# A change to a kernel

A Trainium2 kernel in raw Bass. Each change is traced through the code before it is run; then its result is given, and at the end why.

## The inputs

From the reference program:

~~~python
D_MODEL = 1024
BATCH = 1
SEQ = 512
DEPTH = 1
CTX_LEN = 256
GRID_W = 64
NORM_EPS = 1e-6
A_GROUPS = 8
A_WIDTH = 1024
A_GW = A_WIDTH // A_GROUPS
A_CHUNK = 128
B_HEADS = 8
B_HEAD_DIM = 128
B_WIDTH = B_HEADS * B_HEAD_DIM
B_CHUNK = 64
SHORT_CONV = 3
D_FF = 2816
FFN_CONV = 3
OFF_K = 0
OFF_V = OFF_K + B_WIDTH
OFF_BA = OFF_V + B_WIDTH
OFF_Q = OFF_BA + 4 * B_HEADS
OFF_Z = OFF_Q + B_WIDTH
OFF_U = OFF_Z + B_WIDTH
OFF_AV = OFF_U + A_WIDTH
OFF_GA = OFF_AV + A_WIDTH
OFF_GB = OFF_GA + D_MODEL
IN_COLS = OFF_GB + D_MODEL
STATE_COLS = OFF_Q
_first_inputs = first_inputs
_narrow_inputs = first_inputs
DEPTH_2 = 2
HEAD_DIM = 64
NA_HEADS = 8
NA_WIDTH = NA_HEADS * HEAD_DIM
WIN_R = 8
WIN_C = 16
GQA_Q_HEADS = 8
GQA_KV_HEADS = 2
GQA_GROUP = GQA_Q_HEADS // GQA_KV_HEADS
GQA_WIDTH = GQA_Q_HEADS * HEAD_DIM
GQA_KV_WIDTH = GQA_KV_HEADS * HEAD_DIM
Q_BLOCK = 128
ROPE_THETA = 10000.0
ROT_AXIS = HEAD_DIM // 2
EPS = 1e-6
KV_COLS = 2 * NA_WIDTH + 2 * GQA_KV_WIDTH
def setup_inputs(seed=0):
    out = dict(first_inputs(seed))
    for name, value in second_inputs(seed + 1).items():
        if name != "x":
            out[name + "_2"] = value
    return out
def setup_inputs(seed=0):
    import zlib
    import numpy as np
    out = dict(_drawn_inputs(seed))
    spreads = {}
    factors = {'ctx_2': 8.0,
     'b_ada_2': 8.0,
     'norm_g_2': 8.0,
     'q_norm_a_2': 8.0,
     'k_norm_a_2': 8.0,
     'q_norm_b_2': 8.0,
     'k_norm_b_2': 8.0,
     'rpb_2': 8.0}
    for name, (base, spread) in spreads.items():
        noise = np.random.default_rng([zlib.crc32(name.encode()), seed]).standard_normal(out[name].shape)
        drawn = base * np.exp(spread * noise) if base else spread * noise
        out[name] = jnp.asarray(drawn.astype(out[name].dtype))
    for name, factor in factors.items():
        out[name] = (out[name] * factor).astype(out[name].dtype)
    return out
~~~

## The kernel

This version passes the check below. Parts that the changes do not touch are left out, as marked.

~~~python
from contextlib import ExitStack
import concourse.bass as bass
import numpy as np
from concourse import mybir
F32 = mybir.dt.float32
ACT = mybir.ActivationFunctionType
ALU = mybir.AluOpType
AX_X = mybir.AxisListType.X
P = 128
D = 1024
KT = D // P
SEQ, CTX = 512, 256
TOK = SEQ + CTX
# ... lines 14 to 19 left out
FT = FF // P
# ... lines 21 to 35 left out
START = {"G": 2, "u": 4, "xo": 4, "xd": 4, "b2_z": 4, "b2_xo": 8}
STREAMED = (0, 1, 2, 4)
SUMS = {0: KT + 1, 1: 2 * KT + 2, 2: 3 * KT + 5, 4: 4 * KT + 6}
# ... lines 39 to 63 left out
def down_at(p, c):
    return N_UP + 3 * p + c
MOD_RING = 4
B_GATE1, B_NORM2, B_ADA, B_ALL = 0, 8, 32, 80
VEC = {}
_n = 0
for _name, _w in (("cond", 16), ("cond2", 16), ("norm1", 8), ("norm2", 8), ("final", 8), ("b_mod", 48),
                  ("b_ada", 48), ("norm_2", 16), ("conv", 72), ("onorm", 1), ("fconv", 66), ("fbias", 22),
# ... lines 72 to 87 left out
def build(nc, a_stream, a_vecs, a_ident, a_con1, a_con2, a_x, a_ctx, a_ctx2, a_wba, a_lnrows, a_ws, a_bs, a_bias,
          a_mods, a_conds, a_out):
    ctx = ExitStack()
    with ctx:
# ... lines 92 to 95 left out
        def s(name):
            if name not in sems:
                sems[name] = ctx.enter_context(nc.semaphore(name))
            return sems[name]
# ... lines 100 to 121 left out
        X = keep.take(KT, TOK)
        H = keep.take(KT, TOK)
        modT = keep.take(48, 2)
        adaT = keep.take(48, 2)
        gmod = keep.take(KT, 2)
# ... lines 127 to 129 left out
        sqb = keep.take(2, TOK)
# ... lines 131 to 193 left out
        HT = fp.take(4, 4, HALF)
        WS = fp.take(4, 4 * P)
# ... lines 196 to 203 left out
        plain_sum = xp.take(SEQ)
        thirds = [*(arena[:, cf_at + n * 3 * HALF:cf_at + (n + 1) * 3 * HALF] for n in range(2)),
                  joins[:, 8 * HALF:11 * HALF], rest]
        GT = [[HT[:, n] for n in range(4)],
              [H[:, 4 * j:4 * j + 4, HALF * c:HALF * c + HALF] for j in range(2) for c in range(2)],
              [thirds[n].rearrange("p (k c) -> p k c", k=3) for n in (0, 1, 2, 3)]]
        plain_root = sqb[:, 0, 0:SEQ]
        ctx_sq = flat2(mring)[:, 0:KT * CTX].rearrange("p (k n) -> p k n", k=KT)
# ... lines 212 to 242 left out
        def vec(name, j=0, n=1):
            return vecs[:, VEC[name] + j:VEC[name] + j + n]
# ... lines 245 to 281 left out
        def biased(p, q):
# ... lines 283 to 312 left out
        def _(sp):
# ... lines 314 to 320 left out
            sp.dma_start(a_out, X[:, :, 0:SEQ]).then_inc(s("stored"), 16)
# ... lines 322 to 329 left out
        def _(pe):
# ... lines 331 to 343 left out
            def norm_sums(n, banks, wide):
                if n in STREAMED:
                    pe.wait_ge(s("sqsum"), SUMS[n])
                    m = mm(psum[:, banks[0], 0:SEQ], ones, sqb[:, 1, 0:SEQ])
                    if wide:
                        m = mm(psum[:, banks[1], 0:CTX], ones, sqb[:, 1, SEQ:TOK])
                    m.then_inc(s("nsum"), 1)
            def ctx_norm_sum(count):
                pe.wait_ge(s("sqsum"), count)
                mm(psum[:, 1, 0:CTX], ones, sqb[:, 1, SEQ:TOK]).then_inc(s("nsum"), 1)
# ... lines 354 to 370 left out
            def seven_products(n, banks, w1, w2, sums, kt, b, bt, input_sums, before=None, ready=None, second=None):
                x, y, z = banks
                a11, a12 = w1[:, 0:kt * P], w1[:, kt * P:2 * kt * P]
                part(x, a11, b[0][0], kt, True, False, ready).then_inc(s("seven"), 1)
                if before is not None:
                    before()
                    pe.wait_ge(s("join"), 3 * n - 1)
                pe.wait_ge(s(input_sums[0]), input_sums[1])
                pe.wait_ge(s("wsum"), 4 * n + 1)
                part(z, sums[:, 0], bt[0], kt, True, False).then_inc(s("seven"), 1)
                part(y, a12, b[1][0], kt, True, True, None if ready is None else (ready[0], ready[1] + kt))\
                    .then_inc(s("seven"), 1)
                if second is not None:
                    second()
                pe.wait_ge(s("wsum"), 4 * n + 2)
# ... lines 386 to 388 left out
                part(x, sums[:, 1], bt[1], kt, False, False).then_inc(s("seven"), 1)
                pe.wait_ge(s("wsum"), 4 * n + 3)
                pe.wait_ge(s("snap"), 3 * n + 2)
                part(z, sums[:, 3], b[1][1], kt, False, True).then_inc(s("seven"), 1)
                pe.wait_ge(s("wsum"), 4 * n + 4)
                pe.wait_ge(s("snap"), 3 * n + 3)
                part(x, sums[:, 2], bt[2], kt, False, False).then_inc(s("seven"), 1)
            def last_product(n, x, w2, kt, bt, slots, input_sums=None):
                if input_sums is not None:
                    pe.wait_ge(s("hsum"), input_sums)
                pe.wait_ge(s("join"), 3 * n + 3)
                part(x, w2[:, kt * P:2 * kt * P], bt[3], kt, False, True).then_inc(s("used"), slots)
# ... lines 401 to 472 left out
            for i in range(HEADS):
# ... lines 474 to 503 left out
                for l in range(LEVELS):
# ... lines 505 to 516 left out
                    if l == 0:
                        if i:
                            steps(T_HEAD + 2, range(KT - 1, KT), 6, 7, i)
                        continue
# ... lines 521 to 572 left out
                for n in range(CH):
                    if n:
                        for d in range(2):
                            c = walk(d)[n]
                            pe.wait_ge(s("S"), 10 * i + 2 * (n - 1) + d + 1)
                            mm(psum[:, 2 + 2 * d, 0:P], kT[:, coff(c):coff(c) + P], S[:, d, n, :]).then_inc(s("X"), 1)
# ... lines 579 to 650 left out
            def half_sum(h):
                pe.wait_ge(s("sqsum"), SUMS[1] + h)
                mm(psum[:, 4 + h, 0:CTX], ones, sqb[:, 1, halves[h]]).then_inc(s("nsum"), 1)
            for j in range(KT):
                pe.wait_ge(s("xo"), j - 3 + 4)
                if j < KT - 1:
                    product(T_OUT + j, MG, 4 + j % 4, None, ready=None if j else ("mg", FREE))
                    continue
# ... lines 659 to 678 left out
            def up_pair(n, x, t, i=None, before=True):
# ... lines 680 to 682 left out
                seven_products(n, (4 + x, 6, 7), weights(pe, t, i, 4), weights(pe, t + 1, i, 4), WS, 4, H4, HTq,
# ... lines 684 to 687 left out
                for j in range(2):
                    up_pair(2 * i + 1 + j, 1 - j, T_UP + 4 + 2 * j, i)
            last_product(N_UP - 1, 4, weights(pe, T_UP + 2 * FT - 1), 4, HTq, 2)
            for p in range(4):
                d = 4 * (p % 2)
                if p == 1:
                    pe.wait_ge(s("G"), FT + 2)
                elif p >= 2:
                    pe.wait_ge(s("xd"), 2 * (p - 1) + 4)
                if p == 2:
                    pe.wait_ge(s("nln"), ROOTS["2c"])
                at = {n: psum[:, d + b, HALF * c:HALF * c + HALF]
                      for n, b, c in ((1, 0, 0), (2, 0, 1), (3, 1, 0), (5, 1, 1), (6, 2, 0), (4, 2, 1), (7, 3, 0))}
                for c, kt in enumerate(DOWN_K):
                    n, t = down_at(p, c), T_DOWN + 6 * p + 2 * c
                    w1, w2 = weights(pe, t), weights(pe, t + 1)
                    Gq = quarters(down_rows(c), kt, HALF)
                    def add_part(to, w, moving):
                        for k in range(kt):
                            m = mm(at[to], w[:, k * P:(k + 1) * P], moving[:, k, :], to in (1, 3, 6, 7) and not c and not k,
                                   c == 2 and k == kt - 1)
                        return m
                    if c == 2:
                        pe.wait_ge(s("G"), FT + 2)
                    add_part(1, w1[:, 0:kt * P], Gq[0][0]).then_inc(s("seven"), 1)
                    add_part(2, w1[:, kt * P:2 * kt * P], Gq[1][0]).then_inc(s("seven"), 1)
                    pe.wait_ge(s("wsum"), 4 * n + 3)
                    add_part(3, WS[:, 3], Gq[1][1]).then_inc(s("seven"), 1)
# ... lines 716 to 723 stand in the diff
                    add_part(4, w2[:, kt * P:2 * kt * P], GT[c][3]).then_inc(s("used"), 2)
                    if p == 1 and c == 1:
                        pe.wait_ge(s("xd"), 2 + 4)
                        ctx_norm_sum(SUMS[2] - KT)
            def attention(l):
                us, g = units(l), unit_base(l)
                def scores(u):
                    p, q, b = us[u]
                    if (p, q, b) == (PAIRS, 0, 0):
                        pe.wait_ge(s("b2_rd"), 10 * l + 10)
                    free = u - 2 if p < PAIRS else u - 1
                    if free > 0:
                        pe.wait_ge(s("at_ptx"), tx_before(l, free))
                        pe.wait_ge(s("at_ptc"), g + free)
                    out = score_banks(l, u)
                    def part(a, at, to, lo, hi):
                        K = KA[half(a), p, lo:hi] if p < PAIRS else KB[half(a), lo:hi]
                        return mm(out[:, to:to + hi - lo], ATT[half(a), p, at:at + P], K)
                    if q:
                        for b2 in range(CC):
                            for a in range(2):
                                m = part(a, SEQ + b2 * P, SEQ * a + CTX * b2, SEQ, TOK)
                                if b2:
                                    m.then_inc(s("at_sc"), 1)
                    elif p < PAIRS:
                        for a in range(2):
                            part(a, b * P, SEQ * a, NEAR_AT[b], NEAR_AT[b] + NEAR)
                        for a in range(2):
                            part(a, b * P, SEQ * a + NEAR, SEQ, TOK).then_inc(s("at_sc"), 1)
                    else:
                        part(0, b * P, 0, 0, SEQ)
                        part(1, b * P, SEQ + CTX, SEQ, TOK).then_inc(s("at_s1c"), 1)
                        part(1, b * P, 2 * SEQ, 0, SEQ).then_inc(s("at_sc"), 1)
# ... lines 757 to 772 left out
                def values(u):
                    p, q, b = us[u]
                    near = biased(p, q)
# ... lines 776 to 819 left out
            for l in range(2):
# ... lines 821 to 832 left out
                for k in range(KT):
                    m = near_values(k, range(XC, CH), NORMED["4c" if l else "2c"])
                    if k == 2:
                        pe.wait_ge(s("sqsum"), SUMS[4] + 1 if l else SUMS[2])
                        mm(psum[:, 0, :], ones, sqb[:, 1, 0:SEQ]).then_inc(s("nsum"), 1)
# ... lines 838 to 858 left out
                if l == 0:
                    pe.wait_ge(s("sq"), PRODUCTS[2] + 2 * KT)
                    mm(psum[:, 0, :], ones, plain_sum).then_inc(s("nsum"), 1)
# ... lines 862 to 885 left out
                pe.wait_ge(s("join"), 3 * n + 2)
# ... lines 887 to 920 left out
                def ends(n, w2, kt, bt, slots, input_sums=None):
                    return lambda: last_product(n, banks[n % 2][0], w2, kt, bt, slots, input_sums)
# ... lines 923 to 958 left out
                if l == 0:
# ... lines 960 to 972 left out
                    for k in range(KT):
                        m = mm(psum[:, slot2(3)[0], 0:SEQ], w[:, k * P:(k + 1) * P], MG2[:, k, 0:SEQ],
                               k == 0, k == KT - 1)
                        if k == 2:
                            ctx_norm_sum(SUMS[4])
# ... lines 978 to 981 left out
        def _(act):
            for name in (
                "u", "b2_hrn", "b2_tg",
            ):
                act.nop().then_inc(s(name), START.get(name, FREE))
            f = act.activation
            def norm_root(n, parts, eps=vec("eps"), to=rnorm):
# ... lines 989 to 1003 left out
            act.dma_start(X[:, :, 0:SEQ], a_x).then_inc(s("x_in"), 16)
            act.dma_start(X[:, :, SEQ:TOK], a_ctx).then_inc(s("x_in"), 16)
            act.wait_ge(s("vecs"), 16)
            f(flat(gt[:, 2])[:, 0:16], vec("cond", 0, 16), ACT.Tanh, scale=0.5).then_inc(s("condt"), 1)
            act.wait_ge(s("x_in"), 32)
            for k in range(KT):
                if k >= 2:
                    act.wait_ge(s("sqsum"), k)
                f(first_sq[:, k % 2, :], X[:, k, :], ACT.Square).then_inc(s("nsq"), 1)
# ... lines 1013 to 1023 left out
            f(vec("alog", 0, 16), vec("alog", 0, 16), ACT.Exp).then_inc(s("gab"), 1)
# ... lines 1025 to 1049 left out
            def out_root(i):
                act.wait_ge(s("osum"), i + 1)
                f(orn, psum[:, 5, :], ACT.Ln, scale=1.0 / P, bias=vec("eps")).then_inc(s("orn"), 1)
                act.wait_ge(s("orn"), 2 * i + 1)
                f(orn, orn, ACT.Exp, scale=-0.5, bias=vec("eps", 3)).then_inc(s("orn"), 1)
            centre(0, 0, cbk, 0, 1, 0)
            k_squares(0)
            for i in range(HEADS):
                act.wait_ge(s("ssum"), 2 * i + 1)
                f(sqk[:, 0:SEQ], psum[:, 0, :], ACT.Ln, bias=vec("eps", 1))
                f(sqk[:, SEQ:TOK], psum[:, 1, 0:CTX], ACT.Ln, bias=vec("eps", 1)).then_inc(s("ln"), 1)
# ... lines 1061 to 1074 left out
                f(sqq, psum[:, 4, :], ACT.Ln, bias=vec("eps", 1)).then_inc(s("ln"), 1)
                act.wait_ge(s("ln"), 2 * i + 2)
                f(sqq, sqq, ACT.Exp, scale=-0.5, bias=vec("eps", 2)).then_inc(s("rn"), 1)
# ... lines 1078 to 1119 left out
            act.dma_start(X[:, :, SEQ:TOK], a_ctx2).then_inc(s("b2load"), 16)
# ... lines 1121 to 1138 left out
            f(vst[:, 3, :], vst[:, 2, :], ACT.Ln, scale=1.0 / D, bias=vec("eps")).then_inc(s("vvar"), 1)
# ... lines 1140 to 1156 left out
            f(cf[:, 0, :], psum[:, 0, :], ACT.Identity, scale=vec("fconv", FT), bias=vec("fbias")).then_inc(s("fc"), 1)
            act.wait_ge(s("ft"), 2)
            f(gl[:, 0, :], cf[:, 0, :], ACT.Gelu_apprx_tanh).then_inc(s("fg"), 1)
            def snapshots(n, banks, snaps, w, after=True, ended=None, second=None):
                x, _, z = banks
                if after:
                    act.wait_ge(s("join"), 3 * n - 1)
                act.wait_ge(s("seven"), 6 * n + 1)
                f(snaps[0][:, 0:w], psum[:, x, 0:w], ACT.Copy).then_inc(s("snap"), 1)
                if ended is not None:
                    ended()
                act.wait_ge(s("seven"), 6 * n + 2)
                f(snaps[1][:, 0:w], psum[:, z, 0:w], ACT.Copy).then_inc(s("snap"), 1)
                if second is not None:
                    second()
                act.wait_ge(s("seven"), 6 * n + 4)
                f(snaps[2][:, 0:w], psum[:, x, 0:w], ACT.Copy).then_inc(s("snap"), 1)
            def up_tile(n, x, after=True):
                snapshots(n, (4 + x, 6, 7), snaps1, HALF, after)
                act.wait_ge(s("join"), 3 * n + 2)
                f(cf[:, x, :], up_a, ACT.Identity, scale=vecd("fconv", FT + 1 + n),
                  bias=vecd("fbias", 1 + n)).then_inc(s("fc"), 1)
                act.wait_ge(s("ft"), 2 * n + 4)
                f(gl[:, x, :], cf[:, x, :], ACT.Gelu_apprx_tanh).then_inc(s("fg"), 1)
            up_tile(0, 0, False)
            with act.Fori(0, (N_UP - 1) // 2) as i:
                act.preload_act_table_set("gelu_apprx_tanh_and_others")
                for j in range(2):
                    up_tile(2 * i + 1 + j, 1 - j)
            def first_snapshot(p):
# ... lines 1187 to 1196 stand in the diff
            first_snapshot(2)
            first_snapshot(3)
            act.wait_ge(s("xd"), 8 + 4)
            act.dma_start(con2, a_con2).then_inc(s("b2load"), 16)
            norm_root(2, ((0, SEQ, 0),), eps=vec("eps", 5))
            def head_square(l, j, block_):
                w = TOK if l == 0 or j in CTX_HEADS else SEQ
                if QK_FIRST[l] <= j < 12 and j % 2 == 0:
                    act.wait_ge(s("join"), 3 * qk_at(l, (j - QK_FIRST[l]) // 2) + 2)
                else:
                    act.wait_ge(s("b2_raw"), 13 * l + j + 1 + FREE)
                if j >= 2:
                    act.wait_ge(s("b2_hsum"), 13 * l + j - 1)
                f(hsq[:, j % 2, None, 0:w], block_[..., 0:w], ACT.Square).then_inc(s("b2_hsq"), 1)
            def head_root(l, j):
                both = l == 0 or j in CTX_HEADS
                w = TOK if both else SEQ
                act.wait_ge(s("b2_hsum"), 13 * l + j + 1)
                act.wait_ge(s("b2_qk"), 13 * l + max(j - 1, 0) + FREE)
                m = f(hrn[:, j % 2, 0:SEQ], psum[:, 4, :], ACT.Ln, scale=1.0 / HD, bias=vec("eps"))
                if both:
                    m = f(hrn[:, j % 2, SEQ:TOK], psum[:, 5, 0:CTX], ACT.Ln, scale=1.0 / HD, bias=vec("eps"))
                m.then_inc(s("b2_hrn"), 1)
                act.wait_ge(s("b2_hrn"), 13 * l + j + 1 + FREE)
                f(hrn[:, j % 2, 0:w], hrn[:, j % 2, 0:w], ACT.Exp, scale=-0.5,
                  bias=0.0).then_inc(s("b2_hex"), 1)
            def attention(l):
                us, g = units(l), unit_base(l)
# ... lines 1225 to 1258 left out
            for l in range(2):
# ... lines 1260 to 1263 left out
                if l:
                    norm_root("4c", ((SEQ, TOK, 1),))
                    norm_shift(NORMED["4c"], ((SEQ, TOK, 1),), adaT[:, 24:32, :])
                    norm_root(4, ((0, SEQ, 0),))
                norm_shift(NORMED[4 if l else 2], ((0, SEQ, 0),), adaT[:, 24 * l:24 * l + 8, :])
# ... lines 1269 to 1306 left out
                for j in range(4):
# ... lines 1308 to 1311 left out
                    act.wait_ge(s("join"), 3 * n + 2)
                    f(KA[:, 2, 0:2 * w], KA[:, 0, 0:2 * w], ACT.Tanh, scale=0.5).then_inc(s("zt"), 1)
                    act.wait_ge(s("join"), 3 * n + 3)
# ... lines 1315 to 1318 left out
                for m in range(4):
                    n = pair_at(l, N_MERGE) + 4 * m
                    for q in range(2):
                        snapshots(n + q, banks[(n + q) % 2], snaps2, w, True, ended)
                        act.wait_ge(s("join"), 3 * (n + q) + 2)
                        f(KA[:, 2 * q, 0:2 * w], KA[:, 2 * q, 0:2 * w], ACT.Tanh, scale=0.5).then_inc(s("b2_tg"), 1)
                        act.wait_ge(s("join"), 3 * (n + q) + 3)
# ... lines 1326 to 1336 left out
        def _(dve):
            for name in (
                "ob", "mb", "ma", "mg", "xo", "G", "xd", "b2_qk",
                "b2_z", "b2_mm", "b2_mg", "b2_xo", "b2_raw",
            ):
                dve.nop().then_inc(s(name), START.get(name, FREE))
            tt, ts, stt = dve.tensor_tensor, dve.tensor_scalar, dve.scalar_tensor_tensor
            def bc2(v, n):
                return v[:, :, None].to_broadcast([P, n, 2])
            def gain_times_scale(n, gain, scale):
                stt(gmod, scale, 1.0, bc2(gain, KT), ALU.add, ALU.mult).then_inc(s("gmod"), 1)
                dve.wait_ge(s("gmod"), n + 1)
            def squares_begin(n):
                if n:
                    dve.wait_ge(s("rnorm"), ROOTS[{1: 0, 2: "1b", 4: 3}[n]])
                dve.memset(sqb[:, 1, :], 0.0).then_inc(s("sqsum"), 1)
            def squares_add(n, k, w):
                at = SUMS[n] - KT
                xk = X[:, bass.ds(k, 1), 0:w]
                dve.wait_ge(s("sqsum"), k + at)
                tt(sqb[:, 0:1, 0:w], xk, xk, ALU.mult).then_inc(s("sq"), 1)
                dve.wait_ge(s("sq"), k + PRODUCTS[n] + 1)
                tt(sqb[:, 1:2, 0:w], sqb[:, 1:2, 0:w], sqb[:, 0:1, 0:w], ALU.add).then_inc(s("sqsum"), 1)
            def squares_twice(k):
                at, done = SUMS[2] - KT, PRODUCTS[2]
                xk, x2, gain = X[:, bass.ds(k, 1), 0:SEQ], sqb[:, 0, 0:SEQ], fgain[:, bass.ds(k, 1)]
                dve.wait_ge(s("sqsum"), k + at)
# ... lines 1364 to 1366 left out
                stt(sqb[:, 1, 0:SEQ], x2, gain, sqb[:, 1, 0:SEQ], ALU.mult, ALU.add).then_inc(s("sqsum"), 1)
                tt(plain_sum, plain_sum, x2, ALU.add).then_inc(s("sq"), 1)
            def norm_scale(n, parts, ks=range(KT)):
                dve.wait_ge(s("rnorm"), ROOTS[n])
                for k in ks:
                    for (a, b, j) in parts:
                        h, x, r = H[:, k, a:b], X[:, k, a:b], rnorm[:, a:b]
# ... lines 1374 to 1376 left out
                        m = stt(h, x, gmod[:, k, j:j + 1], r, ALU.mult, ALU.mult)
# ... lines 1378 to 1384 left out
            stt(cnd, flat(gt[:, 2])[:, 0:16].rearrange("p (k c) -> p k c", c=2), 1.0,
                vec("cond", 0, 16).rearrange("p (k c) -> p k c", c=2), ALU.add, ALU.mult).then_inc(s("cond"), 1)
            dve.wait_ge(s("cond"), 1)
            ts(cnd, cnd, 0.5, None, ALU.mult).then_inc(s("cond"), 1)
            squares_begin(0)
            for k in range(KT):
                dve.wait_ge(s("nsq"), k + 1)
                dve.wait_ge(s("sqsum"), k + 1)
                tt(sqb[:, 1, :], sqb[:, 1, :], first_sq[:, k % 2, :], ALU.add).then_inc(s("sqsum"), 1)
# ... lines 1394 to 1396 left out
            tt(modT[:, 0:16, :].rearrange("p (j q) c -> p j q c", q=4),
               psum[:, 4, 0:32].rearrange("p (q j c) -> p j q c", q=4, c=2),
               vec("b_mod", 0, 16).rearrange("p (j q) -> p j q", q=4)[:, :, :, None].to_broadcast([P, 4, 4, 2]), ALU.add)\
                .then_inc(s("pre_mod"), 1)
            dve.wait_ge(s("pre_mod"), 1)
            gain_times_scale(0, vec("norm1", 0, 8), modT[:, 8:16, :])
# ... lines 1403 to 1408 left out
            tt(gt[:, 4], ba[:, :, 16:32], vec("dtb", 0, 16)[:, None, :].to_broadcast([P, CH, 16]), ALU.add)\
# ... lines 1410 to 1421 left out
            stt(gt[:, 9], gt[:, 7], 1.0, gt[:, 6], ALU.is_equal, ALU.mult).then_inc(s("gs"), 1)
# ... lines 1423 to 1425 left out
            stt(gt[:, 10], gt[:, 4], 0.0, gt[:, 10], ALU.max, ALU.add).then_inc(s("gs"), 1)
            dve.wait_ge(s("gs"), 8)
            stt(gt[:, 0], gt[:, 10], -1.0, vec("alog", 0, 16)[:, None, :].to_broadcast([P, CH, 16]),
# ... lines 1429 to 1446 left out
            def outer_taps(i, j, cb, bank, cbank, at, vj):
                w0, w2 = vecd("conv", 8 * vj + i), vecd("conv", 48 + 8 * vj + i)
# ... lines 1449 to 1452 left out
                for p, c, n in parts:
                    stt(c[:, 1:n], p[:, 0:n - 1], w0, c[:, 1:n], ALU.mult, ALU.add).then_inc(s("tap"), 1)
                dve.wait_ge(s("tap"), 5 * i + at + len(parts))
                for p, c, n in parts:
                    m = stt(c[:, 0:n - 1], p[:, 1:n], w2, c[:, 0:n - 1], ALU.mult, ALU.add)
                m.then_inc(s("conv"), 1)
            def silu(i, j, dst, src):
                dve.wait_ge(s("tanh"), 4 * i + j + 1)
                stt(dst, dst, 1.0, src, ALU.add, ALU.mult).then_inc(s("silu"), 1)
            def normed_output(i):
# ... lines 1463 to 1466 left out
                stt(OB[:, bass.ds(i, 1), :], oo[:, None, :], vec("onorm"), z2[:, None, :], ALU.mult, ALU.mult)\
# ... lines 1468 to 1470 left out
            for i in range(HEADS):
# ... lines 1472 to 1508 left out
                for l in range(LEVELS):
                    for g in range(3):
# ... lines 1511 to 1513 left out
                        if l == 0:
# ... lines 1515 to 1517 left out
                            continue
# ... lines 1519 to 1553 left out
                for n in range(CH):
                    if n:
                        for d in range(2):
                            c = walk(d)[n]
                            dve.wait_ge(s("X"), 10 * i + 2 * (n - 1) + d + 1)
                            stt(Y[:, d, :], psum[:, 2 + 2 * d, 0:P], sc[:, 2, c, d:d + 1], vtok[:, c, :],
                                ALU.mult, ALU.add).then_inc(s("Y"), 1)
                    if n < CH - 1:
                        for d in range(2):
# ... lines 1563 to 1565 left out
                            if n:
                                dve.wait_ge(s("S"), 10 * i + 2 * (n - 1) + d + 1)
                                stt(S[:, d, n + 1, :], S[:, d, n, :], eR[:, d, end:end + 1], psum[:, 2 + 2 * d, P:2 * P],
# ... lines 1569 to 1576 left out
            def mod_block(b, dst, conds, i=None, per=0):
# ... lines 1578 to 1582 left out
                for x, c in conds:
                    m = stt(mjunk[:, b % 2, :] if x < len(conds) - 1 else slot, slot, 0.5, cb[:, c, :],
                            ALU.mult, ALU.mult, accum_out=dst(x))
                m.then_inc(s("mod_used"), 1)
            def add_bias(n_blocks, dst, name, at, n, w):
                dve.wait_ge(s("mod_used"), n_blocks)
                tt(dst[:, at:at + n, 0:w], dst[:, at:at + n, 0:w], vec(name, at, n)[:, :, None].to_broadcast([P, n, w]),
                   ALU.add).then_inc(s("biased"), 1)
            dve.wait_ge(s("condt"), 2)
            stt(flat2(cb), flat2(cbt), 1.0, flat2(cb), ALU.add, ALU.mult).then_inc(s("cond"), 1)
# ... lines 1593 to 1607 left out
            modf, adaf = modT.rearrange("p k c -> p (k c)"), adaT.rearrange("p k c -> p (k c)")
            for g in range(8):
# ... lines 1610 to 1613 left out
                stt(gated, psum[:, 4 + g % 2, :], 1.0, bsr[:, g, None, :].to_broadcast([P, XC, P]), ALU.mult, ALU.add)\
# ... lines 1615 to 1619 left out
            with dve.Fori(0, 2) as i:
                for j in range(4):
                    dve.wait_ge(s("gate_tanh"), 8 * i + 2 * j + 1)
                    dve.wait_ge(s("mg"), 4 * i + j + FREE)
                    stt(mB, tB, 1.0, psum[:, 0, :], ALU.add, ALU.mult).then_inc(s("mb"), 1)
                    dve.wait_ge(s("gate_tanh"), 8 * i + 2 * j + 2)
                    dve.wait_ge(s("used"), T_MERGE + 16 * i + 4 * j + 4)
                    stt(mA, tA, 1.0, psum[:, 2, :], ALU.add, ALU.mult).then_inc(s("ma"), 1)
# ... lines 1628 to 1632 left out
            add_bias(B_NORM2, modT, "b_mod", 16, 8, 1)
            add_bias(B_ADA, modT, "b_mod", 24, 24, 1)
            dve.wait_ge(s("biased"), 1)
            ts(gate, modT[:, 16:24, :], 0.5, None, ALU.mult).then_inc(s("gate"), 1)
            dve.wait_ge(s("gate"), 1)
            dve.wait_ge(s("biased"), 2)
            gatef = gate.rearrange("p k c -> p (k c)")
            squares_begin(1)
            gain_times_scale(1, vec("norm2", 0, 8), modT[:, 32:40, :])
            for k in range(KT - 1):
                dve.wait_ge(s("used"), T_OUT + k + 1)
                stt(X[:, k, 0:SEQ], psum[:, 4 + k % 4, :], gatef[:, 2 * k:2 * k + 1], X[:, k, 0:SEQ],
# ... lines 1645 to 1647 left out
            def last_half(h):
                k, a, b = KT - 1, CTX * h, CTX * h + CTX
                stt(X[:, k, a:b], psum[:, 2 if h else 7, a:b], gatef[:, 2 * k:2 * k + 1], X[:, k, a:b],
                    ALU.mult, ALU.add).then_inc(s("xo"), 1)
                dve.wait_ge(s("xo"), k + 1 + h + 4)
                dve.wait_ge(s("sqsum"), SUMS[1] + h - 1)
                tt(sqb[:, 0, a:b], X[:, k, a:b], X[:, k, a:b], ALU.mult).then_inc(s("sq"), 1)
                dve.wait_ge(s("sq"), KT + h)
                tt(sqb[:, 1, a:b], sqb[:, 1, a:b], sqb[:, 0, a:b], ALU.add).then_inc(s("sqsum"), 1)
# ... lines 1657 to 1663 left out
            def outer_up(n, x, a):
                w0, w2 = vecd("fconv", n), vecd("fconv", 2 * FT + n)
# ... lines 1666 to 1668 left out
                stt(c[:, :, 1:GRID_W], a[:, :, 0:GRID_W - 1], w0, c[:, :, 1:GRID_W], ALU.mult, ALU.add)\
                    .then_inc(s("ft"), 1)
                dve.wait_ge(s("ft"), 2 * n + 1)
                stt(c[:, :, 0:GRID_W - 1], a[:, :, 1:GRID_W], w2, c[:, :, 0:GRID_W - 1], ALU.mult, ALU.add)\
# ... lines 1673 to 1683 left out
            def join_first(n, y, snaps, to, w):
                dve.wait_ge(s("seven"), 6 * n + 3)
                dve.wait_ge(s("snap"), 3 * n + 1)
                tt(to, psum[:, y, 0:w], snaps[0][:, 0:w], ALU.add).then_inc(s("join"), 1)
            def join_second(n, z, snaps, to, w):
                dve.wait_ge(s("seven"), 6 * n + 5)
                dve.wait_ge(s("snap"), 3 * n + 3)
                tt(to, psum[:, z, 0:w], snaps[2][:, 0:w], ALU.add).then_inc(s("join"), 1)
            def join_fourth(n, x, snaps, to, w):
                dve.wait_ge(s("seven"), 6 * n + 6)
                tt(to, psum[:, x, 0:w], snaps[1][:, 0:w], ALU.add).then_inc(s("join"), 1)
# ... lines 1695 to 1705 left out
            def up_tile(n, x, m, i=None, last=False):
                dve.wait_ge(s("ft"), 2 * n + 2)
                join_first(n, 6, snaps1, up_a[:, 0:HALF], HALF)
                join_second(n, 7, snaps1, up_a[:, HALF:SEQ], HALF)
                dve.wait_ge(s("G"), n + 3)
                join_fourth(n, 4 + x, snaps1, up_b, HALF)
                if last:
                    first_input_sum(down_rows(0), 4, HALF, GT[0])
                    dve.wait_ge(s("used"), T_UP + 2 * n + 4)
                    other_input_sums(down_rows(0), 4, HALF, GT[0], 4)
                outer_up(n + 1, x, up_a)
                dve.wait_ge(s("fg"), n + 2)
                tt(G[:, bass.ds(n + 1, 1), HALF:SEQ], gl[:, x:x + 1, HALF:SEQ], up_b[:, None, :], ALU.mult)
                dve.wait_ge(s("used"), T_UP + 2 * n + 4)
                tt(G[:, bass.ds(n + 1, 1), 0:HALF], gl[:, x:x + 1, 0:HALF], psum[:, 4 + x:5 + x, 0:HALF], ALU.mult)\
                    .then_inc(s("G"), 1)
                if last:
                    return
                for b in range(2):
                    mod_block(B_ADA + m + b, lambda x: adaf[:, bass.ds(2 * (2 * n + 2 + b) + x, 1)],
                              ((0, 1), (1, 2)), i, 4)
            up_tile(0, 0, 2)
            with dve.Fori(0, (N_UP - 3) // 2) as i:
                for j in range(2):
                    up_tile(2 * i + 1 + j, 1 - j, 4 + 2 * j, i)
            up_tile(N_UP - 2, 1, 4, (N_UP - 3) // 2)
            up_tile(N_UP - 1, 0, 6, (N_UP - 3) // 2, True)
            def late_mod(b):
                mod_block(B_ADA + b, lambda x: adaf[:, 2 * b + x:2 * b + x + 1], ((0, 1), (1, 2)))
# ... lines 1735 to 1763 stand in the diff
                    dve.wait_ge(s("xd"), 2 * p + 4)
                dve.wait_ge(s("seven"), 6 * n + 2)
                dve.wait_ge(s("snap"), done + 9)
                tt(down_a[:, 0:HALF], psum[:, d, HALF:SEQ], snap_d, ALU.add).then_inc(s("join"), 1)
                dve.wait_ge(s("seven"), 6 * n + 5)
                tt(u2, psum[:, d + 2, 0:HALF], snap_d, ALU.add).then_inc(s("join"), 1)
                dve.wait_ge(s("join"), done + 2)
                tt(u4, psum[:, d + 1, HALF:SEQ], u2, ALU.add).then_inc(s("join"), 1)
                dve.wait_ge(s("join"), done + 3)
                tt(down_a[:, HALF:SEQ], psum[:, d + 1, 0:HALF], u4, ALU.add).then_inc(s("join"), 1)
                dve.wait_ge(s("seven"), 6 * n + 6)
# ... lines 1775 to 1788 stand in the diff
                if p == 1:
                    dve.wait_ge(s("gmod"), 4)
                    norm_scale("2c", ((SEQ, TOK, 1),))
            def last_norm(k):
                if k == 0:
                    dve.wait_ge(s("rnorm"), ROOTS[3])
                stt(X[:, k, 0:SEQ], X[:, k, 0:SEQ], vec("final", k), plain_root, ALU.mult, ALU.mult).then_inc(s("xf"), 1)
            def head_raw(l, n, dst, bank, ctx_bank):
                dve.wait_ge(s("used"), T_B2 + L_ALL * l + L_QK + n + 1)
                dve.tensor_copy(dst[..., 0:SEQ], psum[:, bank:bank + 1, :])
                dve.tensor_copy(dst[..., SEQ:TOK], psum[:, ctx_bank:ctx_bank + 1, 0:CTX]).then_inc(s("b2_raw"), 1)
            def head_scale(l, n, dst):
                w = TOK if l == 0 or n in CTX_HEADS else SEQ
                dve.wait_ge(s("b2_hex"), 13 * l + n + 1)
                if QK_FIRST[l] <= n < 12 and n % 2 == 0:
                    dve.wait_ge(s("join"), 3 * qk_at(l, (n - QK_FIRST[l]) // 2) + 2)
                else:
                    dve.wait_ge(s("b2_raw"), 13 * l + n + 1 + FREE)
                stt(dst[..., 0:w], dst[..., 0:w], vec("qk_gain", 4 * l + (n // 4 if n < 12 else 3)),
                    hrn[:, n % 2, None, 0:w], ALU.mult, ALU.mult).then_inc(s("b2_qk"), 1)
            def attention(l):
                us, g = units(l), unit_base(l)
                def maxima(u):
                    p, q, b = us[u]
                    o = stat(u, 0)
                    x = score_banks(l, u)
                    dve.wait_ge(s("at_sc"), 2 * (g + u) + 2)
                    if q:
                        dve.tensor_reduce(st[:, 0, o:o + 4], x[:, 0:2 * SEQ].rearrange("p (n c) -> p n c", n=4),
                                          AX_X, ALU.min).then_inc(s("at_mx"), 2)
                        return
                    if p >= PAIRS:
                        dve.tensor_reduce(st[:, 0, o:o + 2], x.rearrange("p (a c) -> p a c", a=2),
                                          AX_X, ALU.min).then_inc(s("at_mx"), 2)
# ... lines 1823 to 1825 left out
                    dve.tensor_reduce(st[:, 3, o:o + 2], x.rearrange("p (a c) -> p a c", a=2)[:, :, NEAR:SEQ],
                                      AX_X, ALU.min).then_inc(s("at_mc"), 1)
# ... lines 1828 to 1843 left out
                def to_att(u):
# ... lines 1845 to 1847 left out
                    stt(ATT[:, p, at:at + w], psum[:, 6, 0:w], 0.5, rsum[:, 0:w], ALU.mult, ALU.mult)\
# ... lines 1849 to 1857 left out
            for l in range(2):
# ... lines 1859 to 1863 left out
                for j in range(2):
                    g = vec("qk_gain", 4 * l + 1 + j)
# ... lines 1866 to 1921 left out
                for j in range(4):
# ... lines 1923 to 1931 left out
                    stt(KA[:, 2, 0:2 * w], KA[:, 2, 0:2 * w], 1.0, KA[:, 0, 0:2 * w], ALU.add, ALU.mult)\
# ... lines 1933 to 1935 left out
                    def ended(j=j, x=x):
                        dve.wait_ge(s("zt"), 8 * l + 2 * j + 2)
                        stt(KA[:, 3, w:2 * w], KA[:, 3, w:2 * w], 1.0, KA[:, 1, w:2 * w], ALU.add, ALU.mult)
                        stt(KA[:, 3, 0:w], KA[:, 3, 0:w], 1.0, psum[:, x, 0:w], ALU.add, ALU.mult).then_inc(s("zs"), 1)
# ... lines 1940 to 1948 left out
                for m in range(4):
# ... lines 1950 to 1970 left out
                    dve.wait_ge(s("join"), 3 * (n + 2) + 2)
                    stt(m0[:, 0:2 * w], a0[:, 0:2 * w], 1.0, m0[:, 0:2 * w], ALU.add, ALU.mult).then_inc(s("b2_mm"), 1)
                    dve.wait_ge(s("join"), 3 * (n + 2) + 3)
                    stt(m1[:, w:2 * w], a1[:, w:2 * w], 1.0, m1[:, w:2 * w], ALU.add, ALU.mult)
                    dve.wait_ge(s("used"), T0 + L_MERGE + 6 * m + 5)
                    stt(m1[:, 0:w], a1[:, 0:w], 1.0, psum[:, x, 0:w], ALU.add, ALU.mult).then_inc(s("b2_mm"), 1)
                    x, y, z = banks[(n + 1) % 2]
                    t0, t1 = sqb[:, 0], sqb[:, 1]
# ... lines 1979 to 1985 left out
                    dve.wait_ge(s("join"), 3 * (n + 3) + 2)
                    stt(b0[:, 0:2 * w], b0[:, 0:2 * w], 1.0, t0[:, 0:2 * w], ALU.add, ALU.mult).then_inc(s("b2_mm"), 1)
                    dve.wait_ge(s("b2_mm"), done + 3)
                    tt(m0[:, 0:2 * w], m0[:, 0:2 * w], b0[:, 0:2 * w], ALU.add).then_inc(s("b2_mg"), 1)
                    dve.wait_ge(s("join"), 3 * (n + 3) + 3)
                    stt(b1[:, w:2 * w], b1[:, w:2 * w], 1.0, t1[:, w:2 * w], ALU.add, ALU.mult).then_inc(s("b2_mm"), 1)
                    dve.wait_ge(s("b2_mm"), done + 4)
                    tt(m1[:, w:2 * w], m1[:, w:2 * w], b1[:, w:2 * w], ALU.add).then_inc(s("merged"), 1)
                    def ended(m=m, x=x, done=done, m1=m1, b1=b1):
                        dve.wait_ge(s("used"), T0 + L_MERGE + 6 * m + 6)
                        stt(b1[:, 0:w], b1[:, 0:w], 1.0, psum[:, x, 0:w], ALU.add, ALU.mult).then_inc(s("b2_mm"), 1)
# ... lines 1997 to 2008 left out
                ts(gate, adaT[:, 24 * l + 16:24 * l + 24, :], 0.5, None, ALU.mult).then_inc(s("gate"), 1)
# ... lines 2010 to 2012 left out
                def add_latent(k, o, a, b):
                    c0, c1 = a // ROWS, b // ROWS
                    v = grid(X[:, k, 0:SEQ])[:, :, c0:c1]
                    return stt(v, o.rearrange("p (c r) -> p r c", r=ROWS), gatef[:, 2 * k:2 * k + 1], v, ALU.mult, ALU.add)
                def add_context(k, o):
                    v = X[:, k, SEQ:TOK]
                    return stt(v, o, gatef[:, 2 * k + 1:2 * k + 2], v, ALU.mult, ALU.add)
                def last_squares(n, a, b):
                    dve.wait_ge(s("b2_xo"), 2 * (KT - 1) + n + 8)
                    dve.wait_ge(s("sqsum"), SUMS[4] + n - 2)
                    tt(sqb[:, 0, a:b], X[:, KT - 1, a:b], X[:, KT - 1, a:b], ALU.mult).then_inc(s("sq"), 1)
                    dve.wait_ge(s("sq"), PRODUCTS[4] + KT - 1 + n)
                    tt(sqb[:, 1, a:b], sqb[:, 1, a:b], sqb[:, 0, a:b], ALU.add).then_inc(s("sqsum"), 1)
# ... lines 2026 to 2028 left out
                if l == 0:
                    dve.wait_ge(s("xf"), KT)
                    squares_begin(4)
                    gain_times_scale(4, vec("norm_2", 8, 8), adaT[:, 32:40, :])
                o0, o1 = KA[:, 0], KA[:, 1]
                for j in range(4 - (l == 0)):
# ... lines 2035 to 2040 left out
                    dve.wait_ge(s("join"), 3 * n + 2)
# ... lines 2042 to 2046 left out
                    dve.wait_ge(s("join"), 3 * n + 3)
# ... lines 2048 to 2068 left out
        def _(pool):
# ... lines 2070 to 2123 left out
            def weight_sums(n, w1, w2, kt, to, after=True):
                a11, a12, a21, a22 = (w[:, kt * P * c:kt * P * c + kt * P] for w in (w1, w2) for c in range(2))
                sums = [to[:, v, 0:kt * P] for v in range(4)]
                if after:
                    pool.wait_ge(s("seven"), 6 * n - 4)
                add(sums[0], a21, a22, ALU.add).then_inc(s("wsum"), 1)
                pool.wait_ge(s("wsum"), 4 * n + 1)
                if after:
                    pool.wait_ge(s("seven"), 6 * n - 2)
                add(sums[1], sums[0], a11, ALU.subtract).then_inc(s("wsum"), 1)
                pool.wait_ge(s("wsum"), 4 * n + 2)
                if after:
                    pool.wait_ge(s("seven"), 6 * n - 1)
                add(sums[3], a12, sums[1], ALU.subtract).then_inc(s("wsum"), 1)
                if after:
                    pool.wait_ge(s("seven"), 6 * n)
                add(sums[2], a11, a21, ALU.subtract).then_inc(s("wsum"), 1)
            def down_sums(n, w1, w2, kt):
                a11, a12, a21, a22 = (w[:, kt * P * c:kt * P * c + kt * P] for w in (w1, w2) for c in range(2))
                sums = [WS[:, v, 0:kt * P] for v in range(4)]
                pool.wait_ge(s("seven"), 6 * n - 2)
                add(sums[0], a21, a22, ALU.add).then_inc(s("wsum"), 1)
                pool.wait_ge(s("wsum"), 4 * n + 1)
                pool.wait_ge(s("seven"), 6 * n - 1)
                add(sums[1], sums[0], a11, ALU.subtract).then_inc(s("wsum"), 1)
                pool.wait_ge(s("wsum"), 4 * n + 2)
                add(sums[3], a12, sums[1], ALU.subtract).then_inc(s("wsum"), 1)
                pool.wait_ge(s("seven"), 6 * n)
                add(sums[2], a11, a21, ALU.subtract).then_inc(s("wsum"), 1)
            def up_sums(n, t, m, i=None, after=True):
                weight_sums(n, weights(pool, t, i, 4), weights(pool, t + 1, i, 4), 4, WS, after)
                for b in range(2):
                    load_mod(B_ADA + 2 * n + 2 + b, (m + b) % MOD_RING)
            for b in range(2):
                load_mod(B_ADA + b, b)
            up_sums(0, T_UP + 2, 2, after=False)
            with pool.Fori(0, (N_UP - 1) // 2) as i:
                for j in range(2):
                    up_sums(2 * i + 1 + j, T_UP + 4 + 2 * j, 2 * j, i)
            for p in range(4):
                for c, kt in enumerate(DOWN_K):
                    t = T_DOWN + 6 * p + 2 * c
                    if p or c:
                        down_sums(down_at(p, c), weights(pool, t), weights(pool, t + 1), kt)
# ... lines 2168 to 2174 stand in the diff
                w, T0 = half_of(l), T_B2 + L_ALL * l
                hq, to = quarters(H, 4, w), sums_of(HT2, 4, w)
                pool.wait_ge(s("H"), NORMED[4 if l else 2] + KT)
                add(to[0], hq[0][1], hq[0][0], ALU.subtract).then_inc(s("xsum"), 1)
                add(to[2], hq[1][1], hq[0][1], ALU.subtract).then_inc(s("xsum"), 1)
                pool.wait_ge(s("xsum"), 4 * l + 2)
                add(to[1], to[2], hq[0][0], ALU.add).then_inc(s("xsum"), 1)
                pool.wait_ge(s("xsum"), 4 * l + 3)
                add(to[3], hq[1][0], to[1], ALU.subtract).then_inc(s("xsum"), 1)
                def load_tables(p):
                    for a in range(2):
                        pool.dma_start(table[:, 2 * (p % 2) + a, :], a_bias[l, 2 * p + a])\
                            .then_inc(s(f"at_table{p % 2}"), 16)
                def negate_tables(p):
                    pool.wait_ge(s(f"at_table{p % 2}"), 32 * (p // 2 + 1) + 32 * (PAIRS // 2) * l)
                    t = flat(table[:, 2 * (p % 2):2 * (p % 2) + 2, :])
                    pool.tensor_scalar(t, t, -1.0, None, ALU.mult).then_inc(s("at_neg"), 1)
                def qk_sums(p):
                    t = T0 + L_QK + QK_FIRST[l] + 2 * p
                    weight_sums(qk_at(l, p), weights(pool, t), weights(pool, t + 1), 4, WSq)
                if l == 0:
                    qk_sums(0)
                pool.wait_ge(s("b2_va"), CH * l + CH)
                pool.dma_start(VAs[0:HP], VAt[HP:P, 0:3, :]).then_inc(s("at_vs"), 16)
                pool.dma_start(VAs[HP:P], VAt[0:HP, 1:4, :]).then_inc(s("at_vs"), 16)
                if l:
                    qk_sums(0)
                qk_sums(1)
# ... lines 2203 to 2267 left out
def pack_mods(a):
    return np.concatenate([a["w_mod"][0][:, 2048:], a["w_ada_2"][0], a["w_ada_2"][1]], axis=1).T.reshape(B_ALL, P, D)
# ... lines 2270 to 2327 left out
def pack_vecs(a):
# ... lines 2329 to 2331 left out
    parts = {
        "cond": pair(a["c"], a["c_ctx"]), "cond2": pair(a["c_2"], a["c_ctx_2"]),
        "norm1": cols(a["norm1_g"][0]), "norm2": cols(a["norm2_g"][0]), "final": cols(a["final_g"]),
        "b_mod": cols(a["b_mod"][0]), "b_ada": cols(a["b_ada_2"]), "norm_2": cols(a["norm_g_2"]),
# ... lines 2336 to 2364 left out
~~~

## The check

Each version is built for the chip and then run in the instruction-level simulator with its race detector on. The run must end, and the outputs must be finite and agree with the reference within bounds. A version can fail by a data race, a semaphore race, a deadlock, NaN or inf, wrong values, a read of memory that it has not written, or a refusal by the build. The simulator fills memory that was never written with NaN and refuses most reads of bytes that still belong to an earlier tile.

## Change 1, to the kernel above

~~~diff
--- before.py
+++ after.py
@@ -716,8 +716,15 @@
                     pe.wait_ge(s("hsum"), 4 + 4 * c + 1)
                     add_part(5, WS[:, 0], GT[c][0]).then_inc(s("seven"), 1)
                     pe.wait_ge(s("hsum"), 4 + 4 * c + 4)
+                    early = c == 2 and p < 3
+                    if early:
+                        add_part(4, w2[:, kt * P:2 * kt * P], GT[c][3])
                     add_part(6, WS[:, 1], GT[c][1]).then_inc(s("seven"), 1)
                     pe.wait_ge(s("wsum"), 4 * n + 4)
+                    if early:
+                        add_part(7, WS[:, 2], GT[c][2]).then_inc(s("seven"), 1)
+                        pe.nop().then_inc(s("used"), 2)
+                        continue
                     add_part(7, WS[:, 2], GT[c][2]).then_inc(s("seven"), 1)
                     if c == 2:
                         pe.wait_ge(s("join"), 3 * down_at(p, 0) + 2)
@@ -1187,10 +1194,10 @@
                 act.wait_ge(s("join"), 3 * down_at(p, 0))
                 act.wait_ge(s("seven"), 6 * down_at(p, 2) + 2)
                 f(snap_d, psum[:, 4 * (p % 2), 0:HALF], ACT.Copy).then_inc(s("snap"), 9)
+            first_snapshot(0)
             act.wait_ge(s("b2load"), 16)
             act.wait_ge(s("biased"), 3)
             f(ctx_sq, X[:, :, SEQ:TOK], ACT.Square).then_inc(s("nsq"), 1)
-            first_snapshot(0)
             norm_root("2c", ((SEQ, TOK, 1),))
             first_snapshot(1)
             norm_shift(NORMED["2c"], ((SEQ, TOK, 1),), adaT[:, 0:8, :])
@@ -1735,29 +1742,21 @@
             def part_sums(c):
                 first_input_sum(down_rows(c), DOWN_K[c], HALF, GT[c])
                 other_input_sums(down_rows(c), DOWN_K[c], HALF, GT[c], 4 + 4 * c)
+            part_sums(1)
             late_mod(42)
             late_mod(43)
-            part_sums(1)
-            late_mod(44)
             dve.wait_ge(s("G"), FT + 2)
             part_sums(2)
-            for b in range(45, 48):
-                late_mod(b)
-            add_bias(B_ALL, adaT, "b_ada", 0, 48, 2)
+            late_mod(44)
             dve.tensor_copy(gate, modT[:, 40:48, :]).then_inc(s("gate"), 1)
             dve.wait_ge(s("gate"), 2)
             tt(fgain, vec("final", 0, 8), vec("final", 0, 8), ALU.mult).then_inc(s("gate"), 1)
             dve.wait_ge(s("gate"), 3)
             ts(fgain, fgain, EPS, None, ALU.add).then_inc(s("gate"), 1)
-            gain_times_scale(2, vec("norm_2", 0, 8), adaT[:, 8:16, :])
-            tt(gmod[:, :, 0:1], gmod[:, :, 0:1], vec("final", 0, 8)[:, :, None], ALU.mult).then_inc(s("gmod"), 1)
-            squares_begin(2)
-            dve.memset(plain_sum, 0.0)
-            dve.wait_ge(s("nsq"), KT + 1)
-            dve.wait_ge(s("sqsum"), SUMS[2] - KT - 1)
-            dve.tensor_reduce(sqb[:, 1, SEQ:TOK], ctx_sq.rearrange("p k n -> p n k"), AX_X, ALU.add)\
-                .then_inc(s("sqsum"), 1)
             dve.wait_ge(s("gate"), 4)
+            def add_down(k, o):
+                stt(X[:, k, 0:SEQ], o, gatef[:, 2 * k:2 * k + 1], X[:, k, 0:SEQ], ALU.mult, ALU.add)\
+                    .then_inc(s("xd"), 1)
             for p in range(4):
                 d, n, done = 4 * (p % 2), down_at(p, 2), 3 * down_at(p, 0)
                 if p:
@@ -1775,14 +1774,25 @@
                 tt(u3, psum[:, d + 3, 0:HALF], u2, ALU.add).then_inc(s("join"), 1)
                 dve.wait_ge(s("join"), done + 5)
                 tt(down_b[:, HALF:SEQ], psum[:, d + 1, HALF:SEQ], u3, ALU.add).then_inc(s("join"), 1)
-                def add_down(k, o):
-                    stt(X[:, k, 0:SEQ], o, gatef[:, 2 * k:2 * k + 1], X[:, k, 0:SEQ], ALU.mult, ALU.add)\
-                        .then_inc(s("xd"), 1)
                 add_down(2 * p, down_a)
                 dve.wait_ge(s("used"), T_DOWN + 6 * p + 6)
                 tt(down_b[:, 0:HALF], psum[:, d + 2, HALF:SEQ], u3, ALU.add).then_inc(s("join"), 3)
                 dve.wait_ge(s("join"), done + 9)
                 add_down(2 * p + 1, down_b)
+                if p == 0:
+                    for b in range(45, 48):
+                        late_mod(b)
+                    add_bias(B_ALL, adaT, "b_ada", 0, 48, 2)
+                    dve.wait_ge(s("biased"), 3)
+                    gain_times_scale(2, vec("norm_2", 0, 8), adaT[:, 8:16, :])
+                    tt(gmod[:, :, 0:1], gmod[:, :, 0:1], vec("final", 0, 8)[:, :, None], ALU.mult)\
+                        .then_inc(s("gmod"), 1)
+                    squares_begin(2)
+                    dve.memset(plain_sum, 0.0)
+                    dve.wait_ge(s("nsq"), KT + 1)
+                    dve.wait_ge(s("sqsum"), SUMS[2] - KT - 1)
+                    dve.tensor_reduce(sqb[:, 1, SEQ:TOK], ctx_sq.rearrange("p k n -> p n k"), AX_X, ALU.add)\
+                        .then_inc(s("sqsum"), 1)
                 for k in (2 * p, 2 * p + 1):
                     dve.wait_ge(s("xd"), k + 1 + 4)
                     squares_twice(k)
@@ -2168,7 +2178,7 @@
                     else:
                         weight_sums(down_at(p, c), weights(pool, t), weights(pool, t + 1), kt, WS)
                     if p == 0:
-                        for b in ((0, 1, 2), (3,), ())[c]:
+                        for b in ((0,), (1,), (2, 3))[c]:
                             load_mod(B_ADA + 2 * FT + b, b)
             for l in range(2):
                 us, g = units(l), unit_base(l)
~~~

### Trace

1. Hunks in order.
- PE down loop: for `c == 2 and p < 3`, part 4 moves ahead of part 6, the `join` wait is skipped, and `used` rises by 2 on `pe.nop()`. Touches banks d+2 and d+3, `w2`, `GT[2]`, `WS`, `seven`, `used`.
- ACT: `first_snapshot(0)` moves ahead of the `b2load`/`biased` waits and `ctx_sq`. Touches `snap_d`, bank 0, `snap`, `nsq`.
- DVE before the p loop: `part_sums(1)` goes first, `late_mod(44)` follows `part_sums(2)`, and blocks 45 to 47, the bias, gain, memset and reduce leave.
- DVE in the p loop: `add_down` is defined earlier, and the removed block returns after p = 0's second `add_down`, with a new `biased` wait.
- Pool: late loads become (0), (1), (2, 3) for c = 0, 1, 2. Touches the mod ring.

2. PE accumulation order. Does part 4 before part 6 spoil the sum? at[4] is `psum[:, d+2, HALF:SEQ]` and at[6] is `psum[:, d+2, 0:HALF]`. The flag `to in (1, 3, 6, 7) and not c and not k` starts a group only at c = 0. There `early` is false, so part 6 clears the bank before part 4 arrives. At c = 2 neither part starts a group, so both add. Part 4 needs `GT[2][3]`, and `hsum >= 4 + 4*2 + 4 = 16` stands before it. Closed.

3. The removed `join` wait. It kept part 4's write to bank d+2 away from DVE's `tt(u2, psum[:, d + 2, 0:HALF], ...)`. That read waits `seven >= 6*n + 5`, which part 6 now raises after part 4. PE then writes only bank d+3 through part 7. The next p uses the other four banks. p = 2 waits `xd >= 2*(2-1)+4 = 6`, so both p = 0 outputs are added; p = 3 waits 8. p = 1 takes banks 4 to 7 after `G >= FT + 2`, the last up tile's final PSUM read. No bank conflict.

4. DVE's read of part 4. Before the last `down_b` add it waits `used >= T_DOWN + 6*p + 6`, now met by the nop. Is that read early? DVE has already passed `seven >= 6*n + 6`, raised by part 7's last matmul. The Trainium skill's TensorE page says matmuls start and complete in program order, so part 4 has landed. Closed by `seven`, not by `used`.

5. WS reuse. Pool's `down_sums` for tile n+1 waits `seven` at 6n+4, 6n+5 and 6n+6 before replacing `WS[0]`, `WS[1]`/`WS[3]` and `WS[2]`. Parts 5, 6 and 7 raise 4, 5 and 6, and part 3 precedes them. The order of increments is unchanged, so this holds.

6. The weight slots. `used` is raised by 2 per pair of tiles, and is the count that reports `w1` and `w2` finished to the stream. Formerly it rode on the last matmul of `add_part(4, w2[:, kt*P:2*kt*P], GT[c][3])`, the last reader. Now it rides on `pe.nop().then_inc(s("used"), 2)`. Does something else prove part 4 complete? The PE instructions are part 4 (kt = 3 matmuls), part 6 (3), `wait wsum >= 4*n + 4`, part 7 (3), nop.
   The wsum count comes from Pool, whose last sum for tile n waits `seven >= 6*n`, the previous tile's count. It can be met before part 4 even starts, so it does not drain PE. It does prove Pool's own reads of both weights are finished.
   The Trainium skill's PSUM page says a nop is a sequencer instruction that waits only for earlier work to be dispatched, and that an increment on a trailing nop is no completion signal. Nine matmuls fit in the 64-deep queue. Thus the nop may raise `used` while part 4 still reads `w2`. The refill's `used` wait is in the left-out SP lines, so its ring distance cannot be checked. No printed wait on `seven` covers the weights, and the increment that replaced the completion one does not order the last read of `w2` with a refill. Left open as a finding.

7. `part_sums(1)` earlier. It writes `GT[1]`, which lies over H columns 0 to 511. The last up tile waited `used >= T_UP + 2*20 + 4 = T_UP + 44`, all 44 up tiles, so PE has finished reading H. For G, `wait G >= n + 3` with n = 20 gives 23, so rows 0 to 20 are complete; rows 16 to 21 belong to `part_sums(2)` after `G >= 24`. Closed.

8. Loads against late blocks. Pool loads ada block 44 at c = 0, 45 at c = 1, 46 and 47 at c = 2. Slots 2 and 3 previously held 42 and 43, consumed by DVE before `part_sums(2)`. DVE uses 44 before the loop, loaded after `weight_sums` of p = 0, c = 0, which awaits only up work. Blocks 45 to 47 are used after p = 0, and Pool's c = 2 sums wait on c = 1 products. No cycle.

9. ACT and DVE around p = 0. `first_snapshot(0)` waits on `seven` from c = 2, part 2, and is not behind `biased`. DVE's p = 0 gets its `snap`, then raises `biased` to 3; ACT squares the context and raises `nsq` to KT + 1 = 9; DVE reduces. PE at p = 1, c = 1 waits xd 6 and sqsum 21. SUMS[2] is 29; the memset makes 20 and the reduce 21, so both counts arrive. `ctx_sq` lies over the mod ring, but `biased` 3 follows `mod_used` for all 80 blocks. `plain_sum`'s memset precedes the reduce whose sqsum 21 `squares_twice(0)` awaits. Gmod 4 is raised before p = 1 asks for it.

10. Earlier `snap_d`. ACT may write it while DVE still runs blocks 42 to 44. Overlap with `mjunk` depends on an omitted allocation, so no finding is made.

11. Numerics and waits elsewhere close. The one uncovered order is step 6: the slot release from a nop against part 4's reads of `w2`. It is met first at p = 0, c = 2. Whether the race detector gives a PE nop in-order completion is not settled by the page, so the forecast is a data race on the weight slot with moderate confidence. No competing deadlock or value fault was found.

Verdict before the run: it fails with a data race (chance of passing: 47 in 100).

### Result

The version failed with a semaphore race.

~~~text
SemaphoreRace: PE (I-6418) increments semaphore 104:used from 152 to 154 and is not ordered after SP (I-20573)'s wait for it >= 151, which can be met by PE (I-6389) (incremented it to 152) and also by this update: on hardware the wait may pass after either.
~~~

## Trying a fix

Step 6 found the fault: I-6418 is the nop raising `used` from 152 to 154. It is ordered neither after I-6389's increment to 152 nor after I-20573's wait for 151. The increment needs part 4's last matmul, with `wsum` 4n+4 first, covering Pool's weight reads.

~~~diff
--- before.py
+++ after.py
@@ -719,10 +719,10 @@
                     early = c == 2 and p < 3
                     if early:
-                        add_part(4, w2[:, kt * P:2 * kt * P], GT[c][3])
+                        pe.wait_ge(s("wsum"), 4 * n + 4)
+                        add_part(4, w2[:, kt * P:2 * kt * P], GT[c][3]).then_inc(s("used"), 2)
                     add_part(6, WS[:, 1], GT[c][1]).then_inc(s("seven"), 1)
                     pe.wait_ge(s("wsum"), 4 * n + 4)
                     if early:
                         add_part(7, WS[:, 2], GT[c][2]).then_inc(s("seven"), 1)
-                        pe.nop().then_inc(s("used"), 2)
                         continue
                     add_part(7, WS[:, 2], GT[c][2]).then_inc(s("seven"), 1)
~~~

Both `used` increments then ride on matmuls, which complete in order. Parts 6 and 7 read only `WS`, so PE and Pool have finished with both weights at the release. The earlier `wsum` wait makes no cycle: Pool's last sum needs only `seven` 6n. DVE still waits for `seven` 6n+6 before its last PSUM read. The main remaining risk is an overlap of `snap_d` with `mjunk`, or a mod ring count in left-out lines. Chance of passing: 77 in 100.

The patched version passed the check.

The run confirms that the race on `used` is gone and that no fault from `snap_d` or the ring showed; it was not run on a chip. The patch cures the fault. It gives up the overlap of parts 4 and 6 with Pool's fourth sum. "Pool's last sum needs only `seven` 6n" is too narrow: `pool.wait_ge(s("wsum"), 4 * n + 2)` precedes it too. The repeated wait before part 7 is redundant there. "The increment needs part 4's last matmul" is too strict: any later matmul that follows the `wsum` wait completes after part 4 as well.

## Why change 1 failed

The deciding rule is the Trainium skill's, on its PSUM page: a nop waits only for earlier work to be dispatched, so its increment is no completion signal, while one on a matmul fires on completion. Before the change every printed `used` increment of the down loop rode on part 4's last matmul, and matmuls complete in order, so a count could not overtake the one before it. A chip could be harmed too, since SP may be released while weights are still read; what SP does after its wait is left out.

The trace in hindsight. Step 6 found the guilty nop and the right rule, but applied it to one access only: part 4's reads of `w2` in the same tile. It did not ask which other increment of `used` could still be pending. The printed code answers: the c = 1 `add_part(4, ...).then_inc(s("used"), 2)` completes on the engine, while the nop's increment comes from the sequencer. Step 6 itself noted that Pool's last sum waits for `seven >= 6*n`; that count comes from the c = 1 part 7, ahead of the c = 1 part 4, so it leaves that part 4 unordered with the nop.

Step 11 then forecast a data race on the weight slot, where the run reported a semaphore race on `used`. Step 4's finding holds: `seven` 6n + 6 covers the DVE read. The early release of `w2` is real by the same rule, and the patched version does not have it, since the increment is back on the matmul that reads `w2`.

To carry over. When a change moves a semaphore increment from a PE matmul to a `nop`, check it against the earlier increments of that semaphore on the same engine: a wait that an earlier matmul's increment is meant to meet can be met by the nop's instead, before that matmul completes, if the nop's amount suffices without the matmul's, unless the nop is ordered after that increment or after the wait. Here the wait for 151 belongs to the increment to 152, and from 150 the nop's 2 alone can meet it.
